# A change to a kernel

A Trainium2 kernel in raw Bass. Each change is traced through the code before it is run; then its result is given, and at the end why.

## The inputs

From the reference program:

~~~python
D_MODEL = 2048
BATCH = 1
SEQ = 256
DEPTH = 2
CHUNK = 64
N_MIXERS = 2
Q_BLOCK = 128
MLA_HEADS = 16
QK_NOPE = 128
QK_ROPE = 64
V_HEAD = 128
Q_LORA = 512
KV_LORA = 512
ROPE_THETA = 10000.0
MLA_QK = QK_NOPE + QK_ROPE
MLA_WIDTH = MLA_HEADS * V_HEAD
MLA_IN = Q_LORA + KV_LORA + QK_ROPE + MLA_WIDTH
ML_HEADS = 8
ML_QK = 128
ML_V = 256
ML_QK_WIDTH = ML_HEADS * ML_QK
ML_WIDTH = ML_HEADS * ML_V
CONV_W = 4
ML_IN = 2 * ML_QK_WIDTH + 2 * ML_WIDTH + 2 * ML_HEADS + ML_WIDTH
ALPHA = (2 * DEPTH) ** 0.25
BETA = (8 * DEPTH) ** -0.25
EPS = 1e-6
DEPTH_2 = 1
HEAD_DIM = 128
N_HEADS_A = D_MODEL // 256
N_KV_A = max(1, N_HEADS_A // 4)
N_HEADS_B = D_MODEL // 256
GRID_W = 64
NA_ROWS = 8
NA_COLS = 16
ROPE_AXIS_DIM = HEAD_DIM // 2
D_FF = -(-(8 * D_MODEL) // (3 * 256)) * 256
NORM_EPS = 1e-6
D_IN = sum(IN_SPLITS)
_drawn_inputs = setup_inputs
def setup_inputs(seed=0):
    out = dict(first_inputs(seed))
    for name, value in second_inputs(seed + 1).items():
        if name != "x":
            out[name + "_2"] = value
    return out
def setup_inputs(seed=0):
    import zlib
    import numpy as np
    out = dict(_drawn_inputs(seed))
    spreads = {}
    factors = {'mla_q_norm': 8.0,
     'mla_kv_norm': 8.0,
     'ml_conv_b': 8.0,
     'ml_head_norm': 8.0,
     'b_ada_2': 3.21,
     'norm1_w_2': 8.0,
     'q_norm_w_2': 8.0,
     'k_norm_w_2': 8.0,
     'nat_rpb_2': 8.0,
     'norm2_w_2': 3.644}
    for name, (base, spread) in spreads.items():
        noise = np.random.default_rng([zlib.crc32(name.encode()), seed]).standard_normal(out[name].shape)
        drawn = base * np.exp(spread * noise) if base else spread * noise
        out[name] = __import__('jax').numpy.asarray(drawn.astype(out[name].dtype))
    for name, factor in factors.items():
        out[name] = (out[name] * factor).astype(out[name].dtype)
    return out
~~~

## The kernel

This version passes the check below. Parts that the changes do not touch are left out, as marked.

~~~python
from contextlib import ExitStack
import concourse.bass as bass
from concourse import mybir
import numpy as np
ALU = mybir.AluOpType
ACT = mybir.ActivationFunctionType
AX_X = mybir.AxisListType.X
F32 = mybir.dt.float32
F32R = mybir.dt.float32r
I32 = mybir.dt.int32
P = 128
SEQ = 256
TOK = SEQ // P
D = 2048
KD = D // P
COLS = 1024
HALF = 512
RING = 4
# ... lines 19 to 53 left out
B_LO = B_VOZ + 96
B_QA = B_LO + 32
# ... lines 56 to 58 left out
B_VB = B_KB + 16
B_MERGE = B_VB + 16
B_WO = B_MERGE + 96
B_FFN = B_WO + 32
B_DOWN = B_FFN + 16 * FFN_PASSES
TURN_PLAN = (
    "c:dve kr@0:act krt@0:act krT@0:act z1@1:act cT@0:split8 qr@1:act qn0@0:act qn1@1:act qrT@0:dve kn0@1:dve "
# ... lines 66 to 73 stand in the diff
LAST_IN_GROUP = {}
FREED = {}
# ... lines 76 to 87 left out
    FREED[_name] = (_kind, _total[_kind])
# ... lines 89 to 99 left out
BANKS_BEFORE = {_name: 4 * _n for _n, _name in enumerate(
    ("cT", "x1Ta", "x1Tb", "yTa", "yTb", "hTa", "hTb", "mTa", "mTb", "h2Ta", "h2Tb"))}
TURN_COUNT = {}
for _name in GROUP:
# ... lines 104 to 111 stand in the diff
CASTS = {}
for _slot in range(48):
# ... lines 114 to 136 left out
def two_block_kernel(nc, positions, x, xT, pack, const, gate_b, qk_norm, rpbT, mla_w_in, mla_w_qb, mla_w_kvb,
# ... lines 138 to 141 left out
    with ExitStack() as ctx:
        def at(name, kb, shape, dt=F32):
            return nc.alloc_sbuf_tensor_at(name, shape, dt, offset=BASE + int(kb * K))
# ... lines 145 to 149 left out
        XH = at("XH", 48, [P, KD, SEQ], F32R)
        XL = at("XL", 64, [P, KD, SEQ], F32R)
        X = at("X", 80, [P, TOK, D])
        ada_raw = at("ada_raw", 96, [P, RING, HALF])
        acc_g = at("acc_g", 104, [P, D])
        acc_s = at("acc_s", 112, [P, 2, D])
# ... lines 156 to 183 left out
        oz = at("oz", 176.5, [P, TOK, D])
        z_tmp = at("z_tmp", 136, [P, TOK, COLS])
        decay = at("decay", 192.5, [P, 2, 384])
        select = at("select", 195.5, [8, ML_H, P])
# ... lines 188 to 194 stand in the diff
        ybH = at("ybH", 152, [P, N_A, SEQ], F32R)
# ... lines 196 to 202 stand in the diff
        na_bias = at("na_bias", 182, [P, GRID_W, N_A, REL_R])
        prob2 = at("prob2", 194, [P, 3, SEQ])
        probT2 = at("probT2", 197, [P, 2, SEQ])
        merged = sig_a
# ... lines 207 to 212 left out
        tmp = at("tmp", 200, [P, COLS])
        ident = at("ident", 204, [P, P])
        ones = at("ones", 204.5, [P, P])
        pk = at("pk", 205, [P, N_PACK])
        c_act = at("c_act", 206, [P, 16])
        mods = at("mods", 206.0625, [P, 2, 16])
        A_col = at("A_col", 206.1875, [P, 16])
        st = at("st", 206.25, [P, TOK, 4, 6])
        mvar = at("mvar", 206.4375, [P, TOK, 2])
        ss = at("ss", 206.46875, [P, 32])
# ... lines 223 to 260 left out
        ps = ctx.enter_context(nc.psum_tensor("ps", [P, 8 * HALF], F32))
        w_landed = [sem(f"w_landed{i}") for i in range(RING)]
        hi_ready, lo_ready = sem("hi_ready"), sem("lo_ready")
        block_done = sem("block_done")
# ... lines 265 to 269 left out
        freed_sem = {"act": sem("act_freed"), "dve": sem("dve_freed"), "split": tile_split, "taps": taps_done,
                     "product": product_done}
        ada_landed = [sem(f"ada_landed{i}") for i in range(RING)]
        ada_used = sem("ada_used")
# ... lines 274 to 277 left out
        def ev(name):
            if name not in events:
                events[name] = sem("e_" + name)
            return events[name]
# ... lines 282 to 299 left out
        def complete(name):
            if name in BANKS_BEFORE:
                return tiles_turned, BANKS_BEFORE[name] + 4
            return (block_done, LAST_BLOCK[name]) if name in LAST_BLOCK else (turn_done, TURN_COUNT[name])
        def grp(name):
            return GROUP[name] * 4 * HALF
# ... lines 306 to 310 left out
        def landed(n, j):
            two = max(0, min(n + 1, B_DOWN) - B_FFN)
            two = (two + RING - 1 - j) // RING if two > 0 else 0
# ... lines 314 to 324 stand in the diff
        x_starts = (0, 2, 4, 8, 12, KD)
        X_PARTS = len(x_starts) - 1
        def x_part(q):
            return slice(x_starts[q], x_starts[q + 1])
# ... lines 329 to 332 left out
        def _(sp):
# ... lines 334 to 390 left out
            def blocks(n0, nb, w, c0, beside):
# ... lines 392 to 449 left out
            with sp.Fori(0, FFN_PASSES) as q:
                with sp.Fori(0, KD // RING) as g:
                    for j in range(RING):
                        for part, mat in enumerate((w_gate[0], w_up[0])):
                            sp.wait_ge(lo_ready, 16 * q + (RING * g + (B_FFN + j - RING + 1)))
# ... lines 455 to 463 left out
            for c in range(2):
                for q in range(c, 2):
                    cols_ = slice(q * COLS + c * HALF, q * COLS + (c + 1) * HALF)
                    sp.wait_ge(ev(f"result{q}"), 2 + c - q)
                    sp.dma_start(out[0, P:2 * P, cols_], X[:, 1, cols_]).then_inc(ev("stored"), 16)
            sp.wait_ge(ev("stored"), 96)
        @block.gpsimd
        def _(pool):
            def load(name, dst, src):
                pool.dma_start(dst, src).then_inc(ev(name), 16)
            def cst(name, p0=0, p1=P):
                o, n = CONST[name]
# ... lines 476 to 488 stand in the diff
                    with pool.Fori(1, KD // RING) as g:
                        four(0, g, True)
                    u0 = 1
                with pool.Fori(u0, u1) as u:
                    with pool.Fori(0, KD // RING) as g:
                        four(u, g, True)
            def init_acc(acc, b0, n, zeroed):
                for o in range(0, n, HALF):
                    nc.gpsimd.memset(acc[:, o:o + HALF], 0.0).then_inc(acc_zero, 1)
                pool.wait_ge(acc_zero, zeroed)
                pool.dma_start(acc[0:1, :], b_ada[0:1, b0:b0 + n]).then_inc(bias_landed, 16)
# ... lines 500 to 512 left out
            nc.gpsimd.memset(small_raw[:, :, :], 0.0).then_inc(ev("small_zero"), 1)
            pool.wait_ge(ev("small_zero"), 1)
# ... lines 515 to 521 stand in the diff
            load("select", select[:, :, :].rearrange(flat), cst("select", 0, 8))
            row = N_A * REL_R
            for half in range(2):
                load("padded", padded[half, PAD_ROWS:PAD_ROWS + REL_C, :].rearrange("j (h i) -> j h i", h=N_A),
                     rpbT[:, :, 5 - half:5 - half + REL_R])
# ... lines 527 to 544 stand in the diff
            load("final_row", *bcast(final_row[:, :], final_w))
        @block.scalar
        def _(act):
            own = [0]
            def link(ins):
                own[0] += 1
                ins.then_inc(s_act, 1)
                act.wait_ge(s_act, own[0])
            def hi_block(n, j, count):
                act.wait_ge(w_landed[j], count)
                if not isinstance(n, int) or n >= RING:
                    act.wait_ge(block_done, n - RING + 1)
                nc.scalar.copy(hi[:, j, :], raw[:, j, :]).then_inc(hi_ready, 1)
# ... lines 558 to 565 left out
            def rest(n0, nb, g0=1):
                c0 = landed(n0, 0)
                with act.Fori(g0, nb // RING) as g:
                    for j in range(RING):
                        hi_block(RING * g + (n0 + j), j, 16 * g + c0)
            def rest_blocks(n0, b0, b1, before=lambda b: None):
                for b in range(b0, b1):
                    before(b)
                    hi_block(n0 + b, b % RING, landed(n0 + b, b % RING))
            def turn(name):
                act.wait_ge(*complete(name))
                return grp(name)
            def bank_turned(name, n):
                act.wait_ge(tiles_turned, BANKS_BEFORE[name] + n + 1)
            def each_tok(name, dst, func=None, scale=1.0, width=COLS, src=lambda ap: ap, first=None):
# ... lines 581 to 590 left out
                ins.then_inc(freed_sem["act"], 1)
            def whole(name, dst, scale=1.0, width=4 * HALF):
                g = turn(name)
# ... lines 594 to 604 stand in the diff
                        act.wait_ge(tile_split, SPLIT_BASE[names[0]] + kk // 2)
                    ins = nc.scalar.activation(tmp[:, (kk % 4) * SEQ:(kk % 4 + 1) * SEQ],
                                               ps[:, g + k * SEQ:g + (k + 1) * SEQ], ACT.Identity,
                                               scale=gain(kk), bias=shift(kk))
                    if kk % 2 or kk == 0:
                        ins.then_inc(ev(event), 1)
            def half_squares(q, event, scratch, toks=range(TOK)):
                for tok in toks:
                    act.wait_ge(ev(event), 2 * q + tok + 1)
                    nc.scalar.activation(scratch(tok, q), X[:, tok, q * COLS:(q + 1) * COLS], ACT.Square,
                                         accum_out=ss[:, 2 * q + tok:2 * q + tok + 1]).then_inc(ev("x_squares"), 1)
            def rms_tile(n, squares):
                act.wait_ge(ev("x_squares"), squares)
                act.wait_ge(ev("rms"), n)
                for q in range(2):
                    c = slice(q * COLS, (q + 1) * COLS)
                    nc.scalar.mul(h_norm[:, 0, c], X[:, 0, c], ry[:, 0:1]).then_inc(ev("h_norm0"), 1)
            def x_hi(q):
                act.wait_ge(ev(f"xT{q}"), 16)
                nc.scalar.copy(XH[:, x_part(q), :], xT_raw[:, x_part(q), :]).then_inc(ev("x_hi"), 1)
# ... lines 625 to 627 left out
            nc.scalar.copy(hi[:, 0, 0:HALF], raw[:, 0, 0:HALF]).then_inc(ev("hi0_half"), 1)
            act.wait_ge(w_landed[0], 16)
            nc.scalar.copy(hi[:, 0, HALF:COLS], raw[:, 0, HALF:COLS]).then_inc(hi_ready, 1)
# ... lines 631 to 634 left out
            def inputs_before(b):
                if b % RING == 0:
                    x_hi(b // RING + 1)
                if b == 15:
                    act.wait_ge(ev("small1"), 16)
                    nc.scalar.copy(small_parts[:, :, 0, :], small_raw[:, :, :]).then_inc(ev("small_hi"), 1)
# ... lines 641 to 648 left out
            for i in range(4):
                if i >= 2:
                    act.wait_ge(ev("c_squares"), i - 1)
                nc.scalar.activation(tmp[:, (i % 2) * HALF:(i % 2 + 1) * HALF], ps[:, g + i * HALF:g + (i + 1) * HALF],
                                     ACT.Square, accum_out=ss[:, i:i + 1]).then_inc(ev("c_squares"), 1)
            def key_rope_before(b):
                if b == 9:
                    act.wait_ge(*complete("kr"))
                    nc.scalar.copy(krf[:, :], ps[:, grp("kr"):grp("kr") + SEQ]).then_inc(freed_sem["act"], 1)
# ... lines 658 to 664 left out
            ins.then_inc(freed_sem["act"], 1)
# ... lines 666 to 740 left out
            nc.scalar.copy(mods[:, 0, :], columns("ada1a", 0)).then_inc(freed_sem["act"], 1)
# ... lines 742 to 786 left out
            def heads_before(b):
# ... lines 788 to 791 left out
                if b >= 9 and (b - 9) % 4 == 0:
                    h = (b - 9) // 4
                    for tok in range(TOK):
# ... lines 795 to 798 left out
                        nc.scalar.activation(tmp[:, (u % 4) * ML_V:(u % 4 + 1) * ML_V], h_tok[:, h, tok, :], ACT.Square,
                                             accum_out=ss[:, u:u + 1]).then_inc(M2["sq"], 1)
# ... lines 801 to 817 left out
            for q in range(2):
                act.wait_ge(ev("row_made"), q + 1)
                cols_ = slice(q * COLS, (q + 1) * COLS)
                nc.scalar.activation(h_norm[:, 0, cols_], ps[:, row0_at(q):row0_at(q) + COLS], ACT.Square,
                                     accum_out=ss[:, 2 * q:2 * q + 1]) \
                  .then_inc(ev("x_squares" if q else "first_squares"), 1)
                nc.scalar.copy(X[:, 0, cols_], ps[:, row0_at(q):row0_at(q) + COLS]).then_inc(ev("row_copied"), 1)
            for q in range(2):
                cols_ = slice(q * COLS, (q + 1) * COLS)
                act.wait_ge(ev("x2_rows"), 1 + q)
                nc.scalar.activation(h_norm[:, 1, cols_], X[:, 1, cols_], ACT.Square,
                                     accum_out=ss[:, 1 + 2 * q:2 + 2 * q]) \
                  .then_inc(ev("x_squares" if q else "first_squares"), 1)
            act.wait_ge(ev("row_copied"), 2)
            rms_tile(1, 1)
            act.wait_ge(ev("rms"), 2)
# ... lines 834 to 840 stand in the diff
            first4(B_KVA)
            each_tok("qa", lambda t: qa_tok[:, t].rearrange(flat))
            rest(B_KVA, 8)
# ... lines 844 to 847 left out
            whole("qb", qbT[:, :, :].rearrange(flat), HD_SCALE)
            rest(B_KB, 16)
# ... lines 850 to 857 stand in the diff
                    whole("kaT", kaT[:, :, :].rearrange(flat), width=2 * SEQ)
            rest_blocks(B_VB, 4, 16, turned_before)
            first3(B_MERGE)
            each_tok("vb", lambda t: vb_tok[:, t, :])
            fourth(B_MERGE)
            def blk_step(i):
                if i < 32:
# ... lines 865 to 868 left out
                    nc.scalar.activation(prob2[:, i % 3, :], ps[:, o:o + SEQ], ACT.Exp, bias=nmax2[:, i:i + 1],
                                         accum_out=rsum2[:, i:i + 1]).then_inc(A3["exped"], 1)
# ... lines 871 to 877 left out
                if i >= 4 and i % 2 == 0:
# ... lines 879 to 881 left out
                    nc.scalar.copy(H[:, hh, :], ps[:, value_slot:value_slot + SEQ]).then_inc(A3["hi"], 1)
            def gate_half(name, tok, dst):
# ... lines 884 to 886 left out
                else:
                    act.wait_ge(*complete(name))
                    nc.scalar.activation(dst[:, 1, :], T(name, 1), ACT.Sigmoid).then_inc(freed_sem["act"], 1)
            for slot in range(48):
# ... lines 891 to 894 left out
                if slot in (14, 16):
                    gate_half("ga0", (slot - 14) // 2, sig_a[0])
                if slot in (30, 32):
                    act.wait_ge(A3["summed"], N_A)
# ... lines 899 to 905 stand in the diff
            for n in range(3):
                first4(B_MERGE + 72 + 8 * n)
                rest(B_MERGE + 72 + 8 * n, 8)
# ... lines 909 to 923 left out
            rest(B_WO + 16, 16)
            scratch = lambda t, q: h_norm[:, t, q * COLS:(q + 1) * COLS]
            half_squares(1, "x3", scratch, (0,))
# ... lines 927 to 936 stand in the diff
                nc.scalar.activation(tmp[:, :].rearrange("p (t n) -> p t n", t=TOK), gate_up(g)[:, :, 0, :],
                                     ACT.Silu).then_inc(ev("ffn_silu"), 1)
# ... lines 939 to 963 left out
            for tok in range(TOK):
                if tok == 0:
                    half_squares(1, "x4", lambda t, q: xsq[:, 2 * t + q, :], (tok,))
                else:
                    for c in range(2):
                        act.wait_ge(ev("x4"), 4 + c)
                        nc.scalar.activation(xsq[:, 3, c * HALF:(c + 1) * HALF],
                                             X[:, 1, COLS + c * HALF:COLS + (c + 1) * HALF], ACT.Square,
                                             accum_out=ss[:, 3 * (c + 1):3 * (c + 1) + 1]).then_inc(ev("x_squares"), 1)
                    act.wait_ge(ev("last_weighted"), 1)
                    nc.scalar.mul(X[:, 0, COLS:], last_x[:, :], ry[:, 0:1]).then_inc(ev("result2"), 1)
                act.wait_ge(ev("rms"), 5 + tok)
                for c in range(tok + 1):
                    cols_ = slice(c * HALF, (c + 1) * HALF) if tok else slice(0, COLS)
                    nc.scalar.mul(X[:, tok, cols_], X[:, tok, cols_], ry[:, tok:tok + 1]).then_inc(ev("result0"), 1)
            act.wait_ge(ev("result0"), 3)
            act.dma_start(out[0, P:2 * P, HALF:COLS], X[:, 1, HALF:COLS]).then_inc(ev("stored"), 16)
        @block.vector
        def _(dve):
            own = [0]
            def mark(ins):
                own[0] += 1
                ins.then_inc(s_dve, 1)
                return own[0]
            def after(n):
                dve.wait_ge(s_dve, n)
            def link(ins):
                after(mark(ins))
# ... lines 992 to 1011 left out
            def rest(n0, nb, name=None, hooks=(), g0=1):
                if name not in ADA_BESIDE and not hooks:
                    with dve.Fori(g0, nb // RING) as g:
                        for j in range(RING):
                            lo_block(RING * g + (n0 + j), j)
                    return
                rest_blocks(n0, RING, nb, nb, name, hooks)
            def rest_blocks(n0, b0, b1, nb, name=None, hooks=(), before=lambda b: None, beside=None):
                name, start = beside or (name, 0)
                nb -= start
                count = ADA_BESIDE.get(name, 0)
                for b in range(b0, b1):
                    before(b)
                    lo_block(n0 + b, b % RING)
                    done = b - start - RING
                    for m in range(count * done // (nb - RING), count * (done + 1) // (nb - RING)):
                        ada_block((ADA_FIRST[name] + m) // KD, (ADA_FIRST[name] + m) % KD)
                    if done < len(hooks):
                        hooks[done]()
            def turn(name):
                dve.wait_ge(*complete(name))
                return grp(name)
            def free(ins):
                ins.then_inc(freed_sem["dve"], 1)
# ... lines 1036 to 1459 left out
            def norm_factors(u0):
                if u0:
                    dve.wait_ge(M2["y"], u0)
                dve.wait_ge(M2["sq"], u0 + 8)
                rsqrt(8, 1.0 / ML_V, ss[:, u0:u0 + 8])
            def gated(u0, n):
                dve.wait_ge(ev("z_used"), 1 + u0 // 8)
# ... lines 1467 to 1512 left out
            rest_blocks(B_LO, 9, 10, 16, "lo0")
            split_y("yTb", 8, range(4, 8))
# ... lines 1515 to 1526 stand in the diff
                dve.wait_ge(ev("x_squares"), n_squares)
                if src is None:
                    src = ss[:, 4 + tok:5 + tok]
                    link(nc.vector.tensor_tensor(src, ss[:, tok:tok + 1], ss[:, 2 + tok:3 + tok], ALU.add))
                rsqrt(1, 1.0 / D, src, ev("rms"), at=tok)
            def normalise_second(halves):
                for half in halves:
                    cols_ = slice(half * COLS, (half + 1) * COLS)
                    nc.vector.tensor_scalar(h_norm[:, 1, cols_], X[:, 1, cols_], ry[:, 1:2], None, ALU.mult) \
                      .then_inc(ev("h_norm1"), 1)
# ... lines 1537 to 1542 left out
            def x2_rows(tok):
                for q in range(2):
                    cols_ = slice(q * COLS, (q + 1) * COLS)
                    dve.wait_ge(ev(f"x2_weighted{tok}"), q + 1)
                    nc.vector.scalar_tensor_tensor(out=X[:, tok, cols_], in0=X[:, tok, cols_],
                                                   scalar=ry[:, tok:tok + 1], in1=row_b[:, cols_], op0=ALU.mult,
                                                   op1=ALU.add).then_inc(ev("x2_rows"), 1)
# ... lines 1550 to 1553 left out
            last_residual("lo1", 1)
            x2_weighted(1)
# ... lines 1556 to 1562 stand in the diff
            lo_block(B_QA, 0)
# ... lines 1564 to 1570 stand in the diff
            def norm_heads(x, heads, which):
                sq = tmp[:, 0:heads * HD].rearrange("p (h e) -> p h e", e=HD)
# ... lines 1573 to 1579 left out
                def gain():
# ... lines 1581 to 1584 left out
            def rope_heads(x, heads, tok, event):
# ... lines 1586 to 1598 left out
                def sums():
                    mark(nc.vector.tensor_tensor(x0, t[0], t[1], ALU.subtract))
                    nc.vector.tensor_tensor(x1, t[2], t[3], ALU.add).then_inc(ev(event), 1)
                    roped[0] += 1
                    dve.wait_ge(ev(event), roped[0])
                return [products, products2, sums]
            def wait_tables():
                dve.wait_ge(ev("tables2"), 64)
                dve.wait_ge(freed_sem["act"], FREED["qa"][1])
            def wait_kva():
                dve.wait_ge(freed_sem["act"], FREED["kva"][1])
# ... lines 1610 to 1615 left out
            rest(B_QB, 16, "qb", [wait_tables] + steps[0:10])
# ... lines 1617 to 1685 left out
            for n, name in enumerate(("oa0", "ob0", "oa1", "ob1")):
# ... lines 1687 to 1692 left out
                dve.wait_ge(freed_sem["act"], FREED[("ga", "gb")[n % 2] + str(q)][1])
                for tok in range(TOK):
                    if n == 3:
# ... lines 1696 to 1698 left out
                        dve.wait_ge(*(complete(name) if tok else (ev("ob1_half"), 1)))
# ... lines 1700 to 1717 left out
            def gated_token(name, q, tok, row, event):
                xs = X[:, tok, q * COLS:(q + 1) * COLS]
                ins = nc.vector.tensor_tensor(tmp[:, :], T(name, tok), row[:, q * COLS:(q + 1) * COLS], ALU.mult)
                if tok == 0:
                    link(ins)
                else:
                    free(ins)
                    dve.wait_ge(freed_sem["dve"], FREED[name][1])
                nc.vector.tensor_tensor(xs, xs, tmp[:, :], ALU.add).then_inc(ev(event), 1)
                dve.wait_ge(ev(event), 2 * q + tok + 1)
# ... lines 1728 to 1733 left out
            dve.wait_ge(freed_sem["act"], FREED["g1"][1])
            gated_residual("wo0", 0, g_row, "x3")
            rest(B_WO + 16, 16, "wo1")
# ... lines 1737 to 1748 stand in the diff
                up = gate_up(grp(f"ffn{p}"))[:, :, 1, :]
                t = tmp[:, :].rearrange("p (t n) -> p t n", t=TOK)
# ... lines 1751 to 1761 left out
            for p in range(FFN_PASSES):
# ... lines 1763 to 1770 left out
                else:
                    rest(n0, nb, g0=2)
            first4(B_DOWN + KF)
# ... lines 1774 to 1780 stand in the diff
                  .then_inc(ev("x4_weighted"), 1)
            rest(B_DOWN + KF, KF, g0=2)
            dve.wait_ge(ev("down1_half"), 1)
# ... lines 1784 to 1790 stand in the diff
                o = grp("down1") + (2 + c) * HALF
                t = tmp[:, c * HALF:(c + 1) * HALF]
                link(nc.vector.tensor_tensor(t, ps[:, o:o + HALF], g2_row[:, cols_], ALU.mult))
# ... lines 1794 to 1804 stand in the diff
                                               in1=final_row[:, cols_], op0=ALU.mult, op1=ALU.mult) \
                  .then_inc(ev("result1"), 1)
        @block.tensor
        def _(pe):
            mm = nc.tensor.matmul
            def start(name):
                if LAST_IN_GROUP[name] is not None:
                    kind, n = FREED[LAST_IN_GROUP[name]]
                    pe.wait_ge(freed_sem[kind], n)
                return grp(name)
# ... lines 1815 to 1826 left out
            def token_major(name, n0, nb, H, L, need=None, width=COLS, per_block=1, blocks=None,
                            then=lambda b: None, half_done=False, first_free=None):
                b0, b1 = blocks or (0, nb)
                g = start(name) if b0 == 0 and first_free is None else grp(name)
                if first_free is not None:
                    pe.wait_ge(*first_free)
                for b in range(b0, b1 - RING if half_done else b1):
                    pe.wait_ge(lo_ready, n0 + b + 1)
                    for sub in range(per_block):
                        if need is not None:
                            pe.wait_ge(*need(b * per_block + sub))
                        for tok in range(TOK):
                            if first_free is not None and b == 0 and tok == 1:
                                start(name)
                            ins = token_part(g, nb * per_block, H, L, b, tok, per_block, sub)
                    ins.then_inc(block_done, 1)
                    then(b)
                if half_done:
                    for b in range(b1 - RING, b1):
                        pe.wait_ge(lo_ready, n0 + b + 1)
                        if need is not None:
                            pe.wait_ge(*need(b))
                        ins = token_part(g, nb, H, L, b, 0)
                    ins.then_inc(ev(name + "_half"), 1)
                    if half_done == "quarters":
                        for b in range(b1 - RING, b1):
                            ins = token_part(g, nb, H, L, b, 1, cs=(0,))
                        ins.then_inc(ev(name + "_three"), 1)
                    for b in range(b1 - RING, b1):
                        token_part(g, nb, H, L, b, 1, cs=(1,) if half_done == "quarters" else None) \
                            .then_inc(block_done, 1)
# ... lines 1858 to 1910 left out
            def turn_first(name, src, ready, order):
                g = grp(name)
                ends = order[3::4] if order[0][1] != order[1][1] else order[1::2] if order[0][1] == TOK - 1 else ()
                for k, tok in order:
                    if k == 0:
                        pe.wait_ge(*ready[tok])
                    o = g + k * SEQ + tok * P
                    ins = nc.tensor.transpose(ps[:, o:o + P], src[:, tok, k * P:(k + 1) * P], ident[:, :])
                    if (k, tok) in ends:
                        ins.then_inc(tiles_turned, 1)
# ... lines 1921 to 1925 left out
            def unread(o, n):
                for _i in range(n):
                    mm(ps[:, o:o + P], ones[:, :], ones[:, :], start=True, stop=True, skip_group_check=True)
# ... lines 1929 to 1976 left out
            def mla_scores(h):
# ... lines 1978 to 1983 left out
                for blk, (o, nk) in enumerate(MLA_UNITS):
# ... lines 1985 to 1987 left out
                    ins = mm(dst, qrT[:, hd // 2, t], krT[:, hd % 2, 0:nk], start=False, stop=True,
                             skip_group_check=True)
# ... lines 1990 to 2035 left out
            def out_part(b, tok):
# ... lines 2037 to 2041 left out
                if b == 0 and tok == 1:
                    pe.wait_ge(freed_sem["act"], FREED["z0"][1])
# ... lines 2044 to 2060 left out
            for slot in range(16):
                for part in range(2):
                    if slot < RING:
                        out_part(2 * (slot % 2) + part, slot // 2)
                    else:
                        out_part(slot, part)
                mla_step(8 + slot, 1)
# ... lines 2068 to 2083 stand in the diff
            turn_first("x1Ta", X, x1_ready, first_token)
            turn_first("x1Ta", X, x1_ready, second_token)
# ... lines 2086 to 2095 left out
            def prepare_heads():
                pe.wait_ge(freed_sem["act"], FREED["mo_1"][1])
# ... lines 2098 to 2105 left out
            def head_scores(h):
# ... lines 2107 to 2109 left out
                mm(ps[:, b:b + SEQ], select[:, h, :], ge[:, :], start=True, stop=True,
                   skip_group_check=True).then_inc(M2["bc"], 1)
# ... lines 2112 to 2116 left out
                mm(ps[:, b + SEQ:b + SEQ + P], kk[:, P:SEQ], qq[:, P:SEQ], start=True, stop=True,
                   skip_group_check=True).then_inc(M2["st"], 1)
# ... lines 2119 to 2141 left out
            token_major("mz1", B_VOZ + 80, 16, XH, XL, then=lambda b: heads_after(16 + b),
                        first_free=(ev("mz0_first"), 1))
# ... lines 2144 to 2147 left out
            token_major("lo0", B_LO, 16, XH, XL, y_tiles, blocks=(0, 1), first_free=(ev("mz1_first"), 1))
            transposes("yTa", operand_tiles(oz, 0)[8:], {0: (M2["h"], 15), 4: (M2["h"], 16)})
            token_major("lo0", B_LO, 16, XH, XL, y_tiles, blocks=(1, 7))
            pe.wait_ge(M2["y"], 16)
            transposes("yTb", operand_tiles(oz, 8))
            token_major("lo0", B_LO, 16, XH, XL, y_tiles, blocks=(7, 16))
            token_major("lo1", B_LO + 16, 16, XH, XL, half_done=True)
            def ada_row(name, units):
                g = start(name)
                pe.wait_ge(ada_used, 16 * units)
                for n in range(4):
                    ins = mm(ps[:, g + n * HALF:g + (n + 1) * HALF], ones[:, :], acc_g[:, n * HALF:(n + 1) * HALF],
                             start=True, stop=True, skip_group_check=True)
                done(ins)
# ... lines 2162 to 2165 left out
            for n in range(4):
                o = row0_at(n // 2) + n % 2 * HALF
                mm(ps[:, o:o + HALF], ident[:, :], row_b[:, n * HALF:(n + 1) * HALF], start=True, stop=False,
                   skip_group_check=True)
            for n in range(4):
                o = row0_at(n // 2) + n % 2 * HALF
                pe.wait_ge(ev("x2_weighted0"), n // 2 + 1)
                ins = mm(ps[:, o:o + HALF], scale0[:, :], X[:, 0, n * HALF:(n + 1) * HALF], start=False, stop=True,
# ... lines 2174 to 2187 stand in the diff
            token_major("qa", B_QA, 16, XH, XL, h_tiles, blocks=(5, 16))
            token_major("kva", B_KVA, 8, XH, XL, per_block=2)
# ... lines 2190 to 2197 stand in the diff
                                       for tok in range(TOK)])
                if b == 11:
# ... lines 2200 to 2203 left out
            def blk_step(i):
                if i == 0:
                    pe.wait_ge(freed_sem["act"], FREED["vb"][1])
                if i < 32:
# ... lines 2208 to 2212 left out
                    mm(ps[:, o:o + SEQ], q, k, start=True, stop=True, skip_group_check=True).then_inc(A3["scored"], 1)
                if i >= 4 and i % 2 == 0:
# ... lines 2215 to 2219 left out
                    for t in range(TOK):
                        v = vb_tok[:, t, h * HD:(h + 1) * HD] if h < N_A \
                            else kva_tok[:, t, N_KV + (h - N_A) // (N_A // N_KV), :]
                        ins = mm(ps[:, o:o + SEQ], v, probT2[:, t, :], start=(t == 0), stop=(t == TOK - 1),
                                 skip_group_check=True)
# ... lines 2225 to 2234 left out
            def gate_slot(slot):
# ... lines 2236 to 2246 left out
                for b in (base + 2 * pair, base + 2 * pair + 1):
                    if tok == 0:
                        pe.wait_ge(lo_ready, n0 + b + 1)
                    if b == 0:
# ... lines 2251 to 2253 left out
                        else:
                            pe.wait_ge(freed_sem["act"], FREED[last][1])
# ... lines 2256 to 2260 left out
            start("ga0")
            for slot in range(48):
                gate_slot(slot)
# ... lines 2264 to 2270 stand in the diff
            pe.wait_ge(ev("merged"), 2)
            transposes("mTa", operand_tiles(merged[0], 0))
            m_tiles = lambda k: (tile_split, SPLIT_BASE["mTa"] + k // 2 + 1)
            token_major("wo0", B_WO, 16, XH, XL, m_tiles, blocks=(0, 5), first_free=(ev("ob1_first"), 1))
# ... lines 2275 to 2285 stand in the diff
                for f in range(4):
                    for tok in range(TOK):
# ... lines 2288 to 2293 left out
            h2_tiles = chunks_ready("h2Ta")
# ... lines 2295 to 2363 left out
~~~

## The check

Each version is built for the chip and then run in the instruction-level simulator with its race detector on. The run must end, and the outputs must be finite and agree with the reference within bounds. A version can fail by a data race, a semaphore race, a deadlock, NaN or inf, wrong values, a read of memory that it has not written, or a refusal by the build. The simulator fills memory that was never written with NaN and refuses most reads of bytes that still belong to an earlier tile.

## Change 1, to the kernel above

~~~diff
--- before.py
+++ after.py
@@ -66,8 +66,8 @@
     "kn1@0:act v0@1:act v1@0:act z0@1:act mo0@1:dve mo1@0:dve "
     "ada1a@1:act x1Ta@1:split5 mlq@0:taps8 x1Tb:split4 mlk@1:taps8 mv0:act gates:dve mv1@1:act mo_0:act mo_1:act mz0:act mz1@0:act "
     "yTa:split8 lo0:dve yTb:split8 lo1@1:dve "
-    "ada1@0:dve hTa@1:split5 qa:act hTb:split4 kva@1:act qb:act kb:act g1@1:act qaT@1:act kaT@1:act vb@0:act "
-    "ga0@1:act ga1@1:act gb0@1:act gb1:act oa0:dve ob0:dve oa1:dve ob1:dve mTa:split4 wo0:dve mTb:split4 wo1@1:dve "
+    "ada1@0:dve hTa@1:split5 ada2s@0:act qa@0:act hTb:split4 kva@1:act qb:act kb:act qaT@1:act kaT@1:act vb@0:act "
+    "ga0@1:act ga1@1:act gb0@1:act g1@1:act gb1@0:act oa0@1:dve ob0:dve oa1:dve ob1:dve mTa:split4 wo0:dve mTb:split4 wo1@1:dve "
     "ada2@0:dve h2Ta:split5 ffn0:product1 h2Tb@1:split4 ffn1@1:product1").split() \
     + [f"ffn{i}:product1" for i in range(2, FFN_PASSES)] + ["down0:dve", "g2:act", "down1@0:dve"]
 GROUP = {}
@@ -104,8 +104,8 @@
     if _name not in LAST_BLOCK and _name not in BANKS_BEFORE:
         TURN_COUNT[_name] = len(TURN_COUNT) + 1
 ADA_BESIDE = {"z1": 16, "kv": 12, "z0": 16, "mo0": 16, "mo1": 14, "mlq": 0, "mlk": 4, "mv0": 16, "mv1": 16, "mo_0": 16,
-              "mo_1": 16, "mz0": 6, "mz1": 6, "lo0": 16, "lo1": 14,
-              "qa": 8, "kb": 12, "vb": 16, "ga0": 12, "ga1": 12, "gb0": 12, "gb1": 16, "oa0": 6, "ob0": 6, "oa1": 6,
+              "mo_1": 16, "mz0": 8, "mz1": 8, "lo0": 18, "lo1": 16,
+              "qa": 0, "kb": 12, "vb": 16, "ga0": 12, "ga1": 12, "gb0": 12, "gb1": 16, "oa0": 6, "ob0": 6, "oa1": 6,
               "ob1": 6, "wo0": 12, "wo1": 12}
 for _p in range(1, 9):
     ADA_BESIDE[f"ffn{_p}"] = 8
@@ -188,7 +188,7 @@
         h_norm = at("h_norm", 160, [P, TOK, D])
         qa_tok = at("qa_tok", 128, [P, TOK, N_A, HD])
         yaL = at("yaL", 128, [P, N_A, SEQ], F32R)
-        g_row = at("g_row", 136, [P, D])
+        g_row = at("g_row", 104, [P, D])
         qaT = at("qaT", 144, [P, N_A, SEQ])
         yaH = at("yaH", 144, [P, N_A, SEQ], F32R)
         qbT = at("qbT", 152, [P, N_A, SEQ])
@@ -196,7 +196,7 @@
         kbT = at("kbT", 160, [P, N_A, SEQ])
         ybL = at("ybL", 160, [P, N_A, SEQ], F32R)
         vb_tok = at("vb_tok", 168, [P, TOK, N_A * HD])
-        sig_a = [at("sig_a0", 104, [P, TOK, COLS]), at("sig_a1", 168, [P, TOK, COLS])]
+        sig_a = [at("sig_a0", 136, [P, TOK, COLS]), at("sig_a1", 168, [P, TOK, COLS])]
         sig_b = [at("sig_b0", 176, [P, TOK, COLS]), at("sig_b1", 184, [P, TOK, COLS])]
         kva_tok = at("kva_tok", 176, [P, TOK, 4, HD])
         kaT = at("kaT", 180, [P, N_KV, SEQ])
@@ -314,11 +314,11 @@
             return 16 * (n // RING + 1 + two)
         def acc_part(u):
             vec, part = u // 4, (u % 4) * HALF
-            if vec in (2, 5):
-                return acc_g[:, part:part + HALF], 1 if vec == 2 else 3
-            return acc_s[:, vec % 3, part:part + HALF], 0 if vec < 2 else 2
+            if vec in (3, 5):
+                return acc_g[:, part:part + HALF], 2 if vec == 3 else 4
+            return acc_s[:, 1 if vec in (1, 4) else 0, part:part + HALF], (0, 0, 1, None, 3)[vec]
         flat = "p a b -> p (a b)"
-        COPIES = {"ada1a": P, "ada1": P // 2, "ada2": P // 2}
+        COPIES = {"ada1a": P, "ada1": P // 2, "ada2s": P // 2, "ada2": P // 2}
         def columns(name, n):
             o = grp(name) + KD * n * COPIES[name]
             return ps[:, o:o + KD * COPIES[name]].rearrange("p (k c) -> p k c", k=KD)[:, :, 0]
@@ -476,13 +476,13 @@
                 return const[p0:p1, o:o + n]
             def bcast(dst, row):
                 return dst, row.partition_broadcast(P)
-            def ada_units(u0, u1):
+            def ada_units(u0, u1, column=0):
                 def four(u, g, wait):
                     for j in range(RING):
                         if wait:
                             pool.wait_ge(ada_used, 16 * u + (RING * g + (j - RING + 1)))
                         pool.dma_start(ada_raw[:, j, :],
-                                       w_ada[0][bass.ds((RING * g + j) * P, P), bass.ds(u * HALF, HALF)]) \
+                                       w_ada[0][bass.ds((RING * g + j) * P, P), bass.ds((u + column) * HALF, HALF)]) \
                             .then_inc(ada_landed[j], 16)
                 if u0 == 0:
                     four(0, 0, False)
@@ -515,7 +515,8 @@
             for half in range(2):
                 load("small2", small_raw[:, :, 32 * half:32 * half + 8],
                      ml_w_in[0][:, 6144 + 8 * half:6152 + 8 * half].rearrange("(k p) n -> p k n", p=P))
-            init_acc(acc_g[:, :], 2 * D, D, 12)
+            init_acc(acc_s[:, 0, :], 3 * D, D, 12)
+            init_acc(acc_g[:, :], 2 * D, D, 16)
             ada_units(5, 6)
             pool.wait_ge(*complete("gates"))
             load("causal", causal[:, :], cst("causal"))
@@ -527,18 +528,19 @@
                 for end, r0 in enumerate((0, PAD_ROWS + REL_C)):
                     load("padded", padded[half, r0:r0 + PAD_ROWS, :].rearrange("j c -> (j c)")
                          .rearrange("(p n) -> p n", p=32), cst("zeros", 64 * half + 32 * end, 64 * half + 32 * end + 32))
-            ada_units(6, 10)
-            ada_units(10, 12)
+            ada_units(6, 8)
+            ada_units(8, 12, 4)
             pool.wait_ge(*complete("ada1"))
             pool.wait_ge(tile_split, SPLIT_BASE["hTa"] + 5)
-            init_acc(acc_s[:, :, :].rearrange(flat), 3 * D, 2 * D, 20)
+            init_acc(acc_s[:, 1, :], 4 * D, D, 20)
             pool.wait_ge(ev("padded"), 96)
             for qc in range(GRID_W):
                 src = bass.AP(padded.tensor, padded.offset + (GRID_W - 1 - qc) * row,
                               [[(2 * GRID_W - 1) * row, 2], [1, GRID_W * row]])
                 load("bias", na_bias[qc::GRID_W, :, :, :].rearrange("p c h i -> p (c h i)"), src)
-            ada_units(12, 20)
-            pool.wait_ge(*complete("mTa"))
+            ada_units(12, 16, -4)
+            ada_units(16, 20)
+            pool.wait_ge(ev("x3"), 5)
             init_acc(acc_g[:, :], 5 * D, D, 24)
             ada_units(20, N_UNITS)
             pool.wait_ge(*complete("ffn10"))
@@ -594,11 +596,13 @@
                 src = ps[:, g:g + width]
                 (nc.scalar.mul(dst, src, scale) if scale != 1.0 else nc.scalar.copy(dst, src)) \
                     .then_inc(freed_sem["act"], 1)
-            def operand_part(names, part, event, gain, shift):
+            def operand_part(names, part, event, gain, shift, after_fourth=lambda: None):
                 name = names[part]
                 g = grp(name)
                 for k in range(8):
                     kk = 8 * part + k
+                    if k == 4:
+                        after_fourth()
                     if k % 2 == 0:
                         bank_turned(name, k // 2)
                     if kk >= 4 and kk % 2 == 0:
@@ -834,7 +838,10 @@
             nc.scalar.mul(h_norm[:, 1, COLS:], X[:, 1, COLS:], ry[:, 1:2]).then_inc(ev("h_norm1_rest"), 1)
             act.wait_ge(freed_sem["dve"], FREED["ada1"][1])
             modulated = (lambda k: A_col[:, k:k + 1], lambda k: mods[:, 0, k:k + 1])
-            operand_part(("hTa", "hTb"), 0, "h_full", *modulated)
+            def second_shift():
+                turn("ada2s")
+                nc.scalar.copy(mods[:, 1, :], columns("ada2s", 1)).then_inc(freed_sem["act"], 1)
+            operand_part(("hTa", "hTb"), 0, "h_full", *modulated, after_fourth=second_shift)
             rest_blocks(B_QA, 4, 8)
             operand_part(("hTa", "hTb"), 1, "h_full", *modulated)
             rest_blocks(B_QA, 8, 16)
@@ -850,8 +857,6 @@
             first4(B_VB)
             whole("kb", kbT[:, :, :].rearrange(flat))
             def turned_before(b):
-                if b == 11:
-                    whole("g1", g_row[:, :])
                 if b == 13:
                     whole("qaT", qaT[:, :, :].rearrange(flat), HD_SCALE)
                 if b == 15:
@@ -899,7 +904,7 @@
                     gate_half("ga1", (slot - 30) // 2, sig_a[1])
             act.wait_ge(A3["lo"], 2 * N_A)
             each_tok("gb0", lambda t: sig_b[0][:, t, :], ACT.Sigmoid)
-            rest(B_MERGE + 48, 16)
+            rest_blocks(B_MERGE + 48, 4, 16, lambda b: whole("g1", g_row[:, :]) if b == 11 else None)
             first4(B_MERGE + 64)
             each_tok("gb1", lambda t: sig_b[1][:, t, :], ACT.Sigmoid)
             rest(B_MERGE + 64, 8)
@@ -927,10 +932,15 @@
             for j in range(2):
                 hi_block(B_FFN + j, j, landed(B_FFN + j, j))
             rms_tile(3, 5)
-            half_squares(1, "x3", scratch, (1,))
-            for j in range(2, RING):
-                hi_block(B_FFN + j, j, landed(B_FFN + j, j))
+            hi_block(B_FFN + 2, 2, landed(B_FFN + 2, 2))
+            for c in range(2):
+                act.wait_ge(ev("x3"), 4 + c)
+                nc.scalar.activation(h_norm[:, 1, COLS + c * HALF:COLS + (c + 1) * HALF],
+                                     X[:, 1, COLS + c * HALF:COLS + (c + 1) * HALF], ACT.Square,
+                                     accum_out=ss[:, 3 * (c + 1):3 * (c + 1) + 1]).then_inc(ev("x_squares"), 1)
+            hi_block(B_FFN + 3, 3, landed(B_FFN + 3, 3))
             act.wait_ge(freed_sem["dve"], FREED["ada2"][1])
+            modulated = (modulated[0], lambda k: mods[:, 1, k:k + 1])
             operand_part(("h2Ta", "h2Tb"), 0, "h2_full", *modulated)
             def ffn_silu(p):
                 g = turn(f"ffn{p}")
@@ -1515,12 +1525,10 @@
             rest_blocks(B_LO, 10, 16, 16, "lo0")
             first4(B_LO + 16)
             residual("lo0", 0, lambda: rest_blocks(B_LO + 16, 4, 5, 16, "lo1"))
-            def modulation(name, norm, shift):
+            def modulation(name, norm):
                 turn(name)
-                if shift:
-                    mark(nc.vector.tensor_copy(mods[:, 0, :], columns(name, 0)))
                 o = PACK[norm][0]
-                free(nc.vector.scalar_tensor_tensor(out=A_col[:, :], in0=columns(name, int(shift)), scalar=1.0,
+                free(nc.vector.scalar_tensor_tensor(out=A_col[:, :], in0=columns(name, 0), scalar=1.0,
                                                     in1=pk[:, o:o + 16], op0=ALU.add, op1=ALU.mult))
             rest_blocks(B_LO + 16, 5, 16, 16, "lo1")
             def rms_token(tok, n_squares, src):
@@ -1556,7 +1564,7 @@
             x2_rows(1)
             dve.wait_ge(ev("first_squares"), 1)
             rms_token(0, 1, None)
-            modulation("ada1", "norm1", False)
+            modulation("ada1", "norm1")
             dve.wait_ge(ev("first_squares"), 2)
             rms_token(1, 2, None)
             normalise_second((0,))
@@ -1564,7 +1572,7 @@
             split_operand(0, "h_full", B_QA)
             rest_blocks(B_QA, 4, 8, 16)
             split_operand(1, "h_full", B_QA)
-            rest_blocks(B_QA, 8, 16, 16, beside=("qa", 4))
+            rest_blocks(B_QA, 8, 16, 16)
             first4(B_KVA)
             rest(B_KVA, 8, "kva")
             first4(B_QB)
@@ -1737,12 +1745,26 @@
             dve.wait_ge(ev("wo1_half"), 1)
             gated_token("wo1", 1, 0, g_row, "x3")
             rms_token(0, 5, None)
-            turn("wo1")
-            gated_token("wo1", 1, 1, g_row, "x3")
+            for c in range(2):
+                dve.wait_ge(*(complete("wo1") if c else (ev("wo1_three"), 1)))
+                cols_ = slice(COLS + c * HALF, COLS + (c + 1) * HALF)
+                o = grp("wo1") + (2 + c) * HALF
+                t = tmp[:, c * HALF:(c + 1) * HALF]
+                ins = nc.vector.tensor_tensor(t, ps[:, o:o + HALF], g_row[:, cols_], ALU.mult)
+                if c:
+                    free(ins)
+                    dve.wait_ge(freed_sem["dve"], FREED["wo1"][1])
+                else:
+                    link(ins)
+                nc.vector.tensor_tensor(X[:, 1, cols_], X[:, 1, cols_], t, ALU.add).then_inc(ev("x3"), 1)
+            dve.wait_ge(ev("x_squares"), 6)
+            link(nc.vector.tensor_tensor(ss[:, 3:4], ss[:, 3:4], ss[:, 1:2], ALU.add))
+            modulation("ada2", "norm2")
+            dve.wait_ge(ev("x_squares"), 7)
+            link(nc.vector.tensor_tensor(ss[:, 6:7], ss[:, 6:7], ss[:, 3:4], ALU.add))
+            rms_token(1, 7, ss[:, 6:7])
+            normalise_second((0,))
             lo_block(B_FFN, 0)
-            rms_token(1, 6, None)
-            normalise_second((0,))
-            modulation("ada2", "norm2", True)
             normalise_second((1,))
             split_operand(0, "h2_full", B_FFN)
             def ffn_product(p):
@@ -1774,7 +1796,7 @@
             dve.wait_ge(freed_sem["act"], FREED["g2"][1])
             gated_residual("down0", 0, g2_row, "x4")
             rest_blocks(B_DOWN + KF, 4, 8, KF)
-            dve.wait_ge(ev("x_squares"), 8)
+            dve.wait_ge(ev("x_squares"), 9)
             dve.wait_ge(ev("final_row"), 16)
             for tok in range(TOK):
                 nc.vector.tensor_tensor(X[:, tok, 0:COLS], X[:, tok, 0:COLS], final_row[:, 0:COLS], ALU.mult) \
@@ -1784,7 +1806,7 @@
             gated_token("down1", 1, 0, g2_row, "x4")
             nc.vector.tensor_tensor(last_x[:, :], X[:, 0, COLS:], final_row[:, COLS:], ALU.mult) \
               .then_inc(ev("last_weighted"), 1)
-            rms_token(0, 9, None)
+            rms_token(0, 10, None)
             def last_quarter(c):
                 dve.wait_ge(*(complete("down1") if c else (ev("down1_three"), 1)))
                 cols_ = slice(COLS + c * HALF, COLS + (c + 1) * HALF)
@@ -1794,11 +1816,11 @@
                 nc.vector.tensor_tensor(X[:, 1, cols_], X[:, 1, cols_], t, ALU.add).then_inc(ev("x4"), 1)
             last_quarter(0)
             last_quarter(1)
-            dve.wait_ge(ev("x_squares"), 10)
+            dve.wait_ge(ev("x_squares"), 11)
             link(nc.vector.tensor_tensor(ss[:, 3:4], ss[:, 3:4], ss[:, 1:2], ALU.add))
-            dve.wait_ge(ev("x_squares"), 11)
+            dve.wait_ge(ev("x_squares"), 12)
             link(nc.vector.tensor_tensor(ss[:, 6:7], ss[:, 6:7], ss[:, 3:4], ALU.add))
-            rms_token(1, 11, ss[:, 6:7])
+            rms_token(1, 12, ss[:, 6:7])
             for c in range(2):
                 cols_ = slice(COLS + c * HALF, COLS + (c + 1) * HALF)
                 nc.vector.scalar_tensor_tensor(out=X[:, 1, cols_], in0=X[:, 1, cols_], scalar=ry[:, 1:2],
@@ -2068,16 +2090,15 @@
                 mla_step(9 + slot, 0)
             pe.wait_ge(A1["lo"], MLA_H)
             token_major("mo1", B_MO + 16, 16, YH, YL, half_done="quarters")
-            def ada_columns(name, vecs, units):
-                g = start(name)
+            def ada_columns(name, vec, units, n=0, g=None):
+                g = start(name) if g is None else g
                 pe.wait_ge(ada_used, 16 * units)
-                for n, vec in enumerate(vecs):
-                    for k in range(KD):
-                        o = g + (KD * n + k) * COPIES[name]
-                        ins = mm(ps[:, o:o + COPIES[name]], acc_s[:, vec, k * P:(k + 1) * P],
-                                 ones[:, 0:COPIES[name]], start=True, stop=True, skip_group_check=True)
+                for k in range(KD):
+                    o = g + (KD * n + k) * COPIES[name]
+                    ins = mm(ps[:, o:o + COPIES[name]], acc_s[:, vec, k * P:(k + 1) * P],
+                             ones[:, 0:COPIES[name]], start=True, stop=True, skip_group_check=True)
                 done(ins)
-            ada_columns("ada1a", (0,), 4)
+            ada_columns("ada1a", 0, 4)
             start("x1Ta")
             x1_ready = [(ev("normed0"), 1), (ev("normed1"), 1)]
             first_token, second_token = ([(k, tok) for k in range(8)] for tok in range(TOK))
@@ -2174,14 +2195,16 @@
                          skip_group_check=True)
                 if n % 2:
                     ins.then_inc(ev("row_made"), 1)
-            ada_columns("ada1", (1,), 8)
+            ada_columns("ada1", 1, 8)
+            pe.wait_ge(ev("row_copied"), 1)
             start("hTa")
+            ada_columns("ada2s", 0, 12, 1, grp("ada2s"))
             pe.wait_ge(ev("row_copied"), 2)
-            unread(grp("hTa"), 8)
             turn_first("hTa", h_norm, h_ready, first_token)
             turn_first("hTa", h_norm, h_ready, second_token)
             h_tiles = chunks_ready("hTa")
-            token_major("qa", B_QA, 16, XH, XL, h_tiles, blocks=(0, 5))
+            token_major("qa", B_QA, 16, XH, XL, h_tiles, blocks=(0, 5),
+                        first_free=(freed_sem["dve"], FREED["ada1"][1]))
             pe.wait_ge(ev("h_norm0"), 2)
             pe.wait_ge(ev("h_norm1_rest"), 1)
             transposes("hTb", operand_tiles(h_norm, 8))
@@ -2190,8 +2213,6 @@
             feature_major("qb", B_QB, 16, XH, XL)
             feature_major("kb", B_KB, 16, XH, XL)
             def vb_after(b):
-                if b == 6:
-                    ada_row("g1", 12)
                 if b == 9:
                     pe.wait_ge(ev("qk_roped"), 2)
                     transposes("qaT", [(h * SEQ + tok * P, qa_tok[:, tok, h, :]) for h in range(N_A)
@@ -2264,7 +2285,7 @@
                 if slot < 36:
                     blk_step(slot)
             pe.wait_ge(A3["lo"], 2 * N_A)
-            token_major("gb1", B_MERGE + 48, 16, XH, XL)
+            token_major("gb1", B_MERGE + 48, 16, XH, XL, then=lambda b: ada_row("g1", 16) if b == 6 else None)
             for n, name in enumerate(("oa0", "ob0", "oa1", "ob1")):
                 token_major(name, B_MERGE + 64 + 8 * n, 8, *((yaH, yaL) if n % 2 == 0 else (ybH, ybL)),
                             half_done=n == 3)
@@ -2275,11 +2296,12 @@
             pe.wait_ge(ev("merged"), 4)
             transposes("mTb", operand_tiles(merged[1], 0))
             token_major("wo0", B_WO, 16, XH, XL, m_tiles, blocks=(5, 16))
-            token_major("wo1", B_WO + 16, 16, XH, XL, half_done=True)
+            token_major("wo1", B_WO + 16, 16, XH, XL, half_done="quarters")
             h2_ready = [(ev("h_norm0"), 3), (ev("h_norm1"), 2)]
-            ada_columns("ada2", (0, 1), 20)
+            ada_columns("ada2", 1, 20)
             start("h2Ta")
-            turn_first("h2Ta", h_norm, h2_ready, [(k, t) for k in range(8) for t in range(TOK)])
+            turn_first("h2Ta", h_norm, h2_ready, first_token)
+            turn_first("h2Ta", h_norm, h2_ready, second_token)
             def turn_product(p):
                 pe.wait_ge(ev("ffn_product"), p + 1)
                 g = grp(f"ffn{p}")
~~~

### Trace

1. Hunks in order.
- TURN_PLAN: new group `ada2s@0`; `qa@0`; `g1@1` moves to between `gb0` and `gb1@0`; `oa0@1`.
- ADA_BESIDE: mz0/mz1 8, lo0 18, lo1 16, qa 0.
- `g_row` moves 136 to 104; `sig_a0` moves 104 to 136.
- `acc_part`: logical vectors 2 to 5 and their bias indices are remapped; COPIES gains ada2s.
- `ada_units`: takes a column shift.
- Pool: a new `init_acc(acc_s[:, 0, :], 3 * D, D, 12)` directly before the acc_g one; units 8-11 shift +4, 12-15 shift -4; the acc_g reload waits `x3` 5.
- ACT: `second_shift` inside hTa; g1 copied in gb1; x3 squares by quarters; `mods[:, 1]` for h2.
- DVE: modulation without shift; wo1 by quarters; x_squares thresholds +1.
- PE: `ada_columns` takes one vector; ada2s; qa with first_free; g1 in gb1; wo1 quarters; h2Ta token order.

2. Turn order. New `done` order in the plan is ada1, ada2s, qaT, kaT, g1, ada2. PE issues ada1, ada2s, qaT and kaT (in vb), g1 (gb1, b 6), ada2. This agrees with TURN_COUNT. ACT frees ada2s (at k 4 of hTa), qa, kva, qb, kb, qaT, kaT, vb, ga0, ga1, gb0, g1 (b 11), gb1, again the plan order. DVE frees wo1 at c 1, then ada2.

3. Unit arithmetic. Beside counts through lo1: 74 (z1 to mo1) + 4 + 64 + 16 + 18 + 16 = 192 = 16*12, so `ada_columns("ada2s", 0, 12, ...)` is met before qa. Then kb 12, vb 16, ga0, ga1, gb0 12 each: 256 = 16*16, what `ada_row("g1", 16)` wants. gb1 16, oa/ob 24, wo 24: 320 = 16*20 for ada2. Could g1 deadlock? ACT blocks at b 11, PE needs only block 6, and 256 is reached from gb0. No cycle.

4. Columns. Units 8-11 read columns 12-15 (3*D, shift2) into `acc_s[:, 0]`; 12-15 read 8-11 (2*D, g1) into acc_g; 16-19 are 4*D into `acc_s[:, 1]`; 20-23 are 5*D into acc_g. The biases are loaded in the order 0: first pair, 1: 3*D, 2: 2*D, 3: 4*D, 4: 5*D. `acc_part` gives 0,0,1,2,3,4. Memsets: 8, 12, 16, 20, 24, as passed. The values are right.

5. Is `acc_s[:, 0, :]` zeroed while ada1a's matmuls still read it? Lines 500-512 are left out, but units 0-4 precede unit 5 on the ring. Unit 4's last load waits `ada_used` 16*4 + 12 = 76. Beside counts reach 74 with mo1, so 76 comes inside mlk's later blocks. Those need hi blocks that wait `block_done` for blocks PE runs after ada1a and x1Ta. Provided unit 4 is issued before this init, the read is ordered ahead of it.

6. Now the bias DMAs. `init_acc` ends with
`pool.dma_start(acc[0:1, :], b_ada[0:1, b0:b0 + n]).then_inc(bias_landed, 16)`.
Call the 3*D one A and the 2*D one B. Between A and B the pool runs four memsets and `pool.wait_ge(acc_zero, 16)`. acc_zero is raised only by those memsets; it says nothing of A. So A and B are in flight on one semaphore, which stands at 16 from the first init.
The consumer of vector 2 needs A. `acc_part` returns index 1 for it; the wait itself is in left-out lines, but an index whose values count the inits one by one points to a threshold of 32, and vector 3 to 48. With A and B unordered, 16 + 16 is reached by B alone, or by parts of both. The DMA page of the Trainium skill says that two DMAs through one engine are not ordered and warns of exactly this: two in flight on one semaphore let an earlier wait pass before the first has fully landed.

7. Does something else order A before B, or before the wait at 32? Unit 5 loads use `ada_landed[j]`, other semaphores, but the pool issues them on the same queue after A and B. The later pool wait for `complete("gates")` concerns compute. No printed wait on bias_landed stands on pool. In the version before, consecutive inits were separated: acc_g's came after units of the first pair, and the next came after `complete("ada1")`, with earlier biases consumed by the vectors in between. The printed code elsewhere waits only for totals (`padded` 96, `tables2` 64, `stored` 96) or uses a semaphore per slot. The new pair breaks that pattern. This is a finding.

8. g_row at 104 to 112 now lies on acc_g. ACT writes it after g1's matmuls have read acc_g (`turn`). The pool's next memset of acc_g waits `x3` 5; increments are two for wo0, one for wo1 token 0, two for quarters, and the fifth follows the last g_row read (`free(ins)`, then a wait). Closed. sig_a0 at 136 to 144 fits inside the old g_row's place and within its lifetime; qa_tok and yaL end at 136.

9. PSUM. ada2s n 1 writes g + 1024 to g + 2047, banks 2 and 3, while DVE reads ada1 in banks 0 and 1. qa's token 0 waits ada1's free, token 1 runs `start("qa")`, which waits ACT's copy of ada2s. The row pieces: `row_copied` 1 guards ada2s, 2 guards hTa; `row0_at` is left out, so which piece lies where is not shown.

10. x_squares: 2 from x2, 4 after x3's first half, 5 token 0, 6 and 7 quarters, 9 after the first x4 half, then 10, 11, 12. All thresholds match. `ss[:, 3]` and `ss[:, 6]` are added after 6 and 7. `hi_block(B_FFN + 2, ...)` waits block_done B_FFN - 1, reached by wo1 alone. h2Ta: first_token gives no ends, second_token gives `order[1::2]`, four increments, and `h_norm1` reaches 2 with the half normalised. Closed.

11. Weighing. Order, counts, aliases and thresholds agree. What remains is step 6: bias DMAs A and B share `bias_landed` with no wait on it between them on pool. Data would probably be right in time, since both land long before unit 8, so wrong values are less likely than the detector naming the semaphore. The uncertainty is the unseen wait line. The forecast is a semaphore race.

Verdict before the run: it fails with a semaphore race (chance of passing: 35 in 100).

### Result

The version passed the check. It also gave the right result on a Trainium2 chip.

## Why change 1 passed

A near version failed with a data race:

~~~text
RaceCondition: Single-core race (core 0)
READ(acc_g_56) without proper synchronization with prior op WRITE(sig_a0_101) which is Activation instruction #638, but this READ is only synchronized with Activation instructions through #637.
Prior Instruction I-4622 : ACT Activation wait:S[block_done]>=356 out=[dt.float32@sig_a0_101_set+1024:[[2048, 128], [1, 1024]]] in=[dt.float32@ps_set+3072:[[4096, 128], [1, 1024]], 0, 1, 0] func=ActivationFunctionType.Sigmoid  update:S[act_freed]++1
[cut]
~~~

From that version to this one:

~~~diff
--- before.py
+++ after.py
@@ -189,5 +189,5 @@
         qa_tok = at("qa_tok", 128, [P, TOK, N_A, HD])
         yaL = at("yaL", 128, [P, N_A, SEQ], F32R)
-        g_row = at("g_row", 136, [P, D])
+        g_row = at("g_row", 104, [P, D])
         qaT = at("qaT", 144, [P, N_A, SEQ])
         yaH = at("yaH", 144, [P, N_A, SEQ], F32R)
@@ -197,5 +197,5 @@
         ybL = at("ybL", 160, [P, N_A, SEQ], F32R)
         vb_tok = at("vb_tok", 168, [P, TOK, N_A * HD])
-        sig_a = [at("sig_a0", 104, [P, TOK, COLS]), at("sig_a1", 168, [P, TOK, COLS])]
+        sig_a = [at("sig_a0", 136, [P, TOK, COLS]), at("sig_a1", 168, [P, TOK, COLS])]
         sig_b = [at("sig_b0", 176, [P, TOK, COLS]), at("sig_b1", 184, [P, TOK, COLS])]
         kva_tok = at("kva_tok", 176, [P, TOK, 4, HD])
@@ -317,5 +317,5 @@
             if vec in (3, 5):
                 return acc_g[:, part:part + HALF], 2 if vec == 3 else 4
-            return acc_s[:, vec % 2, part:part + HALF], (0, 0, 1, None, 3)[vec]
+            return acc_s[:, 1 if vec in (1, 4) else 0, part:part + HALF], (0, 0, 1, None, 3)[vec]
         flat = "p a b -> p (a b)"
         COPIES = {"ada1a": P, "ada1": P // 2, "ada2s": P // 2, "ada2": P // 2}
@@ -541,5 +541,5 @@
             ada_units(12, 16, -4)
             ada_units(16, 20)
-            pool.wait_ge(*complete("mTa"))
+            pool.wait_ge(ev("x3"), 5)
             init_acc(acc_g[:, :], 5 * D, D, 24)
             ada_units(20, N_UNITS)
~~~

Moving g1 from the vb pass to the gb1 pass keeps `acc_g` live longer. Units 12-15 accumulate into it while kb, vb, ga0, ga1 and gb0 run (12 + 16 + 12 + 12 + 12 blocks, from 192 to 256), and `ada_row("g1", 16)` reads it after that. ACT writes `sig_a0` at slots 14 and 16, inside that stretch. The near version still has `sig_a0` at 104, the address of `acc_g`. Its message names the token 1 sigmoid (I-4622, #638, output offset 1024) and a read of `acc_g_56`. The reader is cut off; it is likely a DVE accumulation, since the g1 matmul first waits in `start("g1")` for gb0's release, which ACT gives after this sigmoid.

`at("sig_a0", 136, ...)` removes that overlap. In the old kernel g1 was taken in vb, before the ga0 sigmoids, and that order protected the same address.

`g_row` takes 104 instead, 8 KiB exactly over `acc_g`. ACT copies g1 only after `turn`, so the matmuls have read the accumulator. The pool's next memset waits for `ev("x3"), 5`: two increments from wo0, one from wo1 token 0, two quarters. With the former `mTa` wait it could overwrite `g_row` before wo1 uses it (not run). The use by wo0 is past by then: unit 19's last load waits for `ada_used` 316, the count is 308 before the blocks beside wo1, and DVE runs wo0's residual ahead of those blocks.

The third differing line is apart from the reported race. `vec % 2` sends vector 4 to `acc_s[:, 0]`, while its bias and `ada_columns("ada2", 1, 20)` use `acc_s[:, 1]`, so the near version would have given wrong values as well (not run).

The rule, that a live accumulator may not share bytes with an unordered write, comes from the message.

The trace in hindsight. Steps 6, 7 and 11 went wrong in taking the wait for A as one that B could meet: DVE waits first for the loads of units 5 to 7, which the pool issues after both on the same queue. The printed code shows no wait on `bias_landed`, so the threshold was supplied. What is printed is only that two loads raise one semaphore with no wait on that semaphore between them on pool. The DMA page's warning about a shared semaphore applies where a wait can pass on a mixture of both counts; the simulator reported no such race and the chip gave right values. Neither proves the pair ordered on every chip run.

Step 8 checked `g_row` and the x3 count correctly, but closed `sig_a0` with "within its lifetime" and never asked why it had to leave 104. The beside counts of step 3 (192 to 256 over kb to gb0), set against slots 14 and 16, show that the old address would have raced and that `sig_a0` had to move. The sums 74, 192, 256 and 320 and the other thresholds recount correctly.

To carry over. When a change delays the last read of an accumulator, list each buffer at the same address that is written in the added interval, and check that the next refill waits for the last reader of whatever now occupies those bytes. Do not base a forecast on a semaphore threshold that is not printed.
